# A change to a kernel

A Trainium2 kernel in raw Bass. Each change is traced through the code before it is run; then its result is given, and at the end why.

## The inputs

From the reference program:

~~~python
D_MODEL = 1024
BATCH = 1
SEQ = 512
DEPTH = 1
HEAD_DIM = 64
A_Q_HEADS = 8
A_KV_HEADS = 2
A_WINDOW = 128
B_GROUPS = ((128, 1), (512, 4), (2048, 16))
B_HEADS_PER_GROUP = 8
A_WIDTH = A_Q_HEADS * HEAD_DIM
B_WIDTH = B_HEADS_PER_GROUP * HEAD_DIM
N_BRANCHES = 2
N_BUCKETS = 32
MAX_DISTANCE = 1024
REL_HEADS = A_Q_HEADS + len(B_GROUPS) * B_HEADS_PER_GROUP
PROJ_SIZES = (A_WIDTH, A_KV_HEADS * HEAD_DIM, A_KV_HEADS * HEAD_DIM,
              len(B_GROUPS) * B_WIDTH, len(B_GROUPS) * B_WIDTH, len(B_GROUPS) * B_WIDTH,
              A_WIDTH, B_WIDTH, N_BRANCHES * D_MODEL)
IN_WIDTH = sum(PROJ_SIZES)
EPS = 1e-6
NEG_INF = -1e30
DEPTH_2 = 2
D_MIX = D_MODEL
A_HEADS = 4
A_WIDTH_2 = A_HEADS * HEAD_DIM
A_CHUNK = 128
B_HEADS = 8
B_DK = 64
B_DV = 64
B_WIDTH_2 = B_HEADS * B_DV
B_CONV = 4
B_CHUNK = 64
C_HEADS = 4
C_DK = 32
C_DV = 64
C_KEY = C_HEADS * C_DK
C_WIDTH = C_HEADS * C_DV
C_RANK = 16
C_TAU = 16.0
C_CHUNK = 64
D_FF = 2816
EPS_2 = 1e-5
def setup_inputs(seed=0):
    out = dict(first_inputs(seed))
    for name, value in second_inputs(seed + 1).items():
        if name != "x":
            out[name + "_2"] = value
    return out
def setup_inputs(seed=0):
    import zlib
    import numpy as np
    out = dict(_drawn_inputs(seed))
    spreads = {}
    factors = {'norm_gain': 8.0,
     'q_norm_a': 8.0,
     'k_norm_a': 8.0,
     'q_norm_b': 8.0,
     'k_norm_b': 8.0,
     'sink_a': 8.0,
     'b_merge': 8.0,
     'sgu_ln_g_2': 8.0,
     'sgu_ln_b_2': 58.326,
     'sgu_b_2': 3.52,
     'gdn_norm_g_2': 2.719,
     'gla_gate_up_2': 3.661,
     'gla_gate_b_2': 8.0,
     'gla_norm_g_2': 5.053}
    for name, (base, spread) in spreads.items():
        noise = np.random.default_rng([zlib.crc32(name.encode()), seed]).standard_normal(out[name].shape)
        drawn = base * np.exp(spread * noise) if base else spread * noise
        out[name] = jnp.asarray(drawn.astype(out[name].dtype))
    for name, factor in factors.items():
        out[name] = (out[name] * factor).astype(out[name].dtype)
    return out
~~~

## The kernel

This version passes the check below. Parts that the changes do not touch are left out, as marked.

~~~python
from contextlib import ExitStack
from itertools import chain
import numpy as np
import concourse.bass as bass
from concourse import mybir
F32 = mybir.dt.float32
F32R = mybir.dt.float32r
ALU = mybir.AluOpType
ACT = mybir.ActivationFunctionType
AXX = mybir.AxisListType.X
P = 128
TOK = 512
D = 1024
KT = D // P
# ... lines 15 to 20 left out
CH = 64
NCH = TOK // CH
PAIRS = 4
# ... lines 24 to 44 left out
MERGE0 = GATE0 + 4
BASE = MERGE0 + 12 + 4
TILES = 2 * MERGE0
UNITS = 128
# ... lines 49 to 68 left out
def v_tile(n):
    return max(j for j in range(2 * PROJ) if tile_kind(j) == ("v", 0 if n < 4 else n - n % 2))
def slots():
    steps = [(6, 7), (8, 9), (10, 11)] + [(12 + 3 * i, 13 + 3 * i, 14 + 3 * i) for i in range(13)]
    share, last = {}, {0: -5, 1: -5, 2: -4, 3: -3, 4: -2, 5: -1}
# ... lines 74 to 145 left out
CONST_AT, CONSTS = const_columns()
NC = CONSTS.shape[1]
# ... lines 148 to 152 left out
PAIR_DVE = 9
SIGNALS = {
    "mean_matrix_set": "1 / D is written",
    "apart_pe": "nobody waits for these three: such an increment stands between a wait and",
    "apart_dve": "an instruction that is to carry no wait of its own",
    "apart_pool": "(the same, on GpSimd)",
    "columns_set": "VectorE has set the constant columns",
    "consts_in": "constants",
    "bias_consts_in": "constants of the bias rows",
    "x_in0": "tiles 0 and 1 of the input",
# ... lines 163 to 168 stand in the diff
    "layer_params_in": "a layer's parameters",
    "spatial_params_in": "a layer's spatial gating parameters",
    "stored": "the output is in DRAM",
    "chunk_hi": "ScalarE has rounded a chunk to its hi part",
    "chunk_lo": "a chunk's lo part is written",
    "chunk_used": "TensorE is through with a chunk",
    "x_parts": "a tile of x's parts are written",
    "hidden_hi": "two hidden tiles' hi parts",
    "hidden_lo": "and their lo parts",
    "z_sum": "the running sum of z over tiles",
    "ln_shift": "the mean of the first four tiles",
    "ln_shifted": "a tile less that mean",
    "ln_square": "a shifted tile's square",
    "ln_square_sum": "added to the sum of squares",
# ... lines 183 to 188 stand in the diff
    "ln_std": "root by token",
    "ln_rstd": "1 / std over all partitions",
    "ln_centred": "a centred tile",
    "ln_scaled": "a tile times gain / std",
    "ln_x": "ScalarE has written a tile of x",
    "ln_hi": "its hi part",
    "conv_first": "first tap (ScalarE)",
    "conv_tap": "a further tap (VectorE)",
    "conv_silu": "silu of two tiles",
    "head_square": "squares of a tile",
    "head_ms": "mean squares of a group of tiles, by token",
# ... lines 200 to 204 left out
    "gla_pe": "TensorE: scores, keys by token, state increments, outputs",
    "gla_gate_act": "ScalarE: steps of the gates",
    "gla_half": "TensorE: scores, then outputs of the first two heads",
    "gla_keys": "keys by token",
    "gla_dve": "VectorE: gates, decayed q and k, states",
# ... lines 210 to 226 left out
    "sq_x": "square of a tile of x",
# ... lines 228 to 231 left out
    "h_tile_hi": "its hi part",
    "h_tile_lo": "its lo part",
# ... lines 234 to 294 left out
def program(nc, stream, pk, sg, consts, bias_consts, rel, p1, x_in, out):
    with ExitStack() as ctx:
# ... lines 297 to 300 left out
        def sb(name, kb, shape, dt=F32):
            return nc.alloc_sbuf_tensor_at(name, shape, dt, offset=OFS + int(kb * K1))
        OFS = (nc.sbuf_base + 31) // 32 * 32
        raw = sb("raw", 0, [P, 2, 2048])
        wh = sb("wh", 16, [P, 2, 2048], F32R)
        wl = sb("wl", 32, [P, 2, 2048], F32R)
        x = sb("x", 48, [P, KT, TOK])
        xh = sb("xh", 64, [P, KT, TOK], F32R)
        xl = sb("xl", 80, [P, KT, TOK], F32R)
# ... lines 310 to 318 left out
        const = sb("cst", 196, [P, NC])
# ... lines 320 to 324 left out
        pT = sb("pT", 136, [P, PAIRS, NCH, CH])
        LT = sb("LT", 144, [P, PAIRS, NCH, CH])
        Tm = sb("Tm", 152, [P, PAIRS, NCH, CH])
        TT = sb("TT", 160, [P, PAIRS, NCH, CH])
        tmp = sb("tmp", 168, [P, 6, TOK])
# ... lines 330 to 361 left out
        ps = nc.alloc_psum_tensor("ps", [P, 8, TOK], F32)
# ... lines 363 to 379 left out
        bsq = sb("bsq", 175.5, [P, 6, TOK])
# ... lines 381 to 383 left out
        mean_matrix = sb("fm", 128, [P, P])
        rms = sb("rms", 195.5, [P, 2, 4])
        bias_cst = sb("c2", 132, [P, 2048])
# ... lines 387 to 392 stand in the diff
        denominators = sb("std", 109, [P, 2, P])
        stat_terms = sb("stm", 110, [P, 4, P])
# ... lines 395 to 401 left out
        def C(name):
            a, w = CONST_AT[name]
            return const[:, a:a + w]
        sel = C("sel").rearrange("p (a b) -> p a b", a=PAIRS)
        seln = C("seln").rearrange("p (a b) -> p a b", a=2)
        head_mean2 = C("head_mean").rearrange("p (b i) -> p b i", b=2)[:, :, 0]
        def bc(v, n=NCH):
            return v.unsqueeze(1).to_broadcast([P, n, v.shape[1]])
        def col(v):
            return v.unsqueeze(2).to_broadcast([P, v.shape[1], CH])
        def chunks(v):
            return v.rearrange("p (c t) -> p c t", t=CH)
# ... lines 414 to 434 left out
        IN_CQK, IN_AU, IN_ROWS, IN_CV, IN_AV, IN_CR, IN_QKV, IN_Z = 0, 1, 2, 3, 4, 5, 6, 12
# ... lines 436 to 485 left out
        def between(l, pe, j, q):
# ... lines 487 to 495 left out
                pe.sem_inc(s["apart_pe"], 1)
# ... lines 497 to 521 left out
                pe.sem_inc(s["apart_pe"], 1)
# ... lines 523 to 527 left out
                pe.sem_inc(s["apart_pe"], 1)
# ... lines 529 to 534 left out
            if at in ((10, 2), (10, 3)):
                pe.wait_ge(*((s["gla_dve"], l * 16 + 16) if q == 2 else (s["gla_half"], l * 2 + 2)))
                two = (0, 1) if q == 2 else (2, 3)
# ... lines 538 to 550 left out
                pe.sem_inc(s["apart_pe"], 1)
# ... lines 552 to 557 left out
                pe.sem_inc(s["apart_pe"], 1)
# ... lines 559 to 563 left out
                pe.sem_inc(s["apart_pe"], 1)
# ... lines 565 to 585 left out
        def in_products_act(l, act, round_chunk):
            ac = nc.scalar
            into = {IN_AU: (au, ACT.Gelu_apprx_tanh), IN_AV: (av, ACT.Gelu_apprx_tanh), IN_CR: (cr, ACT.Silu)}
            for j in range(IN_Z):
# ... lines 590 to 592 left out
                if j in into:
                    dst, fn = into[j]
# ... lines 595 to 792 left out
        def mixer_pe(l, pe, chunk_q, out_early):
            te = nc.tensor
            d0 = l * PAIR_DVE * PAIRS
# ... lines 796 to 800 left out
                pe.sem_inc(s["apart_pe"], 1)
# ... lines 802 to 811 left out
                    pe.sem_inc(s["apart_pe"], 1)
# ... lines 813 to 821 left out
                pe.sem_inc(s["apart_pe"], 1)
# ... lines 823 to 847 left out
            pe.wait_ge(evac[0], n_evac(l, 0, OFF_IN) + IN_Z // 2 + 1)
            turned(1)
            pe.wait_ge(s["conv_silu"], l * 6 + 6)
            pe.sem_inc(s["apart_pe"], 1)
            by_token(vT, 0, V_BANK[0])
            first_t_done(0)
            z_tile(IN_Z + 1, 1)
# ... lines 855 to 858 left out
            pe.sem_inc(s["apart_pe"], 1)
            by_token(vT, 1, V_BANK[1])
            pe.wait_ge(evac[1], n_evac(l, 1, OFF_IN) + IN_Z // 2 + 1)
            pe.sem_inc(s["apart_pe"], 1)
            for pr in (2, 3):
                by_token(vT, pr, V_BANK[pr])
            for pr, ready in ((0, (s["pair_act"], l * 8 + 7)), (1, (s["pair_dve"], d0 + 3 * PAIR_DVE + 5)), (2, (s["pair_dve"], d0 + 3 * PAIR_DVE + 6)), (3, (s["pair_dve"], d0 + 3 * PAIR_DVE + 7))):
                pe.wait_ge(*ready)
                pe.sem_inc(s["apart_pe"], 1)
# ... lines 868 to 878 stand in the diff
                    for c in range(NCH):
                        for b in (0, 64):
                            mm = te.matmul(ps[b:b + 64, pr, c * CH:(c + 1) * CH], tmp[b:b + 64, pr, c * CH:(c + 1) * CH],
# ... lines 882 to 887 stand in the diff
                    pe.wait_ge(s["level_t"], l * LV_DVE + lev * 8 + (pr + 7 if last and pr >= 2 else 2 * pr + 6))
                    pe.sem_inc(s["apart_pe"], 1)
                    for a, (lt, rt) in enumerate(((TT, Xb), (Xb, TT))):
                        if a or not last:
                            for c in range(NCH):
                                for b in (0, 64):
# ... lines 894 to 900 stand in the diff
            pe.wait_ge(s["factored"], (l + 1) * 3 * PAIRS)
            pe.sem_inc(s["apart_pe"], 1)
# ... lines 903 to 914 left out
            for c in range(NCH):
                st = state[:, c % 2]
                pe.wait_ge(s["rec_state"], l * 9 + c + 1)
                pe.sem_inc(s["apart_pe"], 1)
# ... lines 919 to 923 left out
                    pe.sem_inc(s["apart_pe"], 1)
# ... lines 925 to 929 left out
                pe.sem_inc(s["apart_pe"], 1)
# ... lines 931 to 937 left out
        def mixer_act(l, act, round_chunk):
            ac = nc.scalar
            d0 = l * PAIR_DVE * PAIRS
# ... lines 941 to 947 left out
            def gate(j):
                p = j % 2
                act.wait_ge(s["chunk_used"], n + j + 1)
                ac.activation(zs[:, 2 * p:2 * p + 2, :], ps[:, 2 * p:2 * p + 2, :], ACT.Silu).then_inc(evac[p], 1)
            def by_token(dst, pr, m, bank):
                act.wait_ge(s["by_token_ps"], l * 8 + m + 1)
                ac.activation(dst[:, pr], chunks(ps[:, bank, :]), ACT.Copy).then_inc(s["by_token_sb"], 1)
            pair(0)
            gate(IN_Z)
            round_chunk(n + IN_Z + 2, 0)
# ... lines 958 to 960 left out
            gate(IN_Z + 1)
# ... lines 962 to 968 left out
            act.wait_ge(s["pair_dve"], d0 + PAIR_DVE * PAIRS)
            ac.activation(gtot[:, :, :], glast[:, :, :], ACT.Exp).then_inc(s["factor_act"], 1)
# ... lines 971 to 982 stand in the diff
            for c in range(NCH):
                act.wait_ge(s["rec_out"], l * 8 + c + 1)
                ac.activation(oT[:, :, c * CH:(c + 1) * CH], ps[:, 1 + c % 2, 0:256].rearrange("p (a t) -> p a t", t=CH), ACT.Copy).then_inc(s["rec_out_sb"], 1)
# ... lines 986 to 990 left out
        def mix_hi(l, act, tiles):
            act.wait_ge(s["chunk_used"], c_no(l, OFF_OUT))
            for k, src, name, n in tiles:
                act.wait_ge(s[name], l * {"spatial_done": 2, "delta_done": 4, "gla_done": 2}[name] + n)
                nc.scalar.activation(xh[:, k, :], src, ACT.Copy).then_inc(s["mixed_hi"], 1)
        def mix_rest(l, pool, tiles, n0):
            for m, (k, src) in enumerate(tiles):
                pool.wait_ge(s["mixed_hi"], l * 8 + n0 + m + 1)
                nc.gpsimd.tensor_tensor(xl[:, k, :], src, xh[:, k, :].bitcast(F32), ALU.subtract).then_inc(s["mixed_lo"], 1)
        def mixer_pool(l, pool):
            gp = nc.gpsimd
            for j in range(IN_Z):
                rest(pool, c_no(l, OFF_IN) + j + 2, j % 2)
                if j == 2:
                    pool.wait_ge(s["spatial_params_in"], l * 16 + 16)
                    gp.tensor_tensor(sgw, sgw, C("upper128").unsqueeze(1).to_broadcast([P, 4, P]), ALU.mult).then_inc(s["spatial_pool"], 1)
                if j == 6:
                    pool.wait_ge(s["spatial_dve"], l * 16 + 13)
                    gp.tensor_tensor(av[:, :, :], av[:, :, :], sgp[:, SG_G:SG_G + 256].unsqueeze(1).to_broadcast([P, 4, 256]), ALU.mult).then_inc(s["spatial_pool"], 1)
                    pool.wait_ge(s["spatial_pool"], l * 3 + 2)
                    gp.tensor_tensor(av[:, :, :], av[:, :, :], sgp[:, SG_B:SG_B + 256].unsqueeze(1).to_broadcast([P, 4, 256]), ALU.add).then_inc(s["spatial_pool"], 1)
            for pr in range(PAIRS):
# ... lines 1013 to 1022 stand in the diff
                    pool.wait_ge(s["level_x"], l * 20 + lev * 4 + pr + 1)
                    pool.sem_inc(s["apart_pool"], 1)
                    gp.tensor_tensor(chunks(tmp[:, pr, :]), LT[:, pr], bc(const[:, lev * 64 + a0:lev * 64 + a0 + 64]), ALU.mult).then_inc(s["level_l"], 1)
# ... lines 1026 to 1033 stand in the diff
                gp.tensor_tensor(bk[:, lev], kN[:, lev], by_token(bgN, lev), ALU.mult).then_inc(s["factored"], 1)
                gp.tensor_tensor(vN[:, lev], vN[:, lev], by_token(bN, lev), ALU.mult).then_inc(s["factored"], 1)
                pool.wait_ge(s["factored"], l * 3 * PAIRS + 3 * lev + 2)
                gp.tensor_tensor(kN[:, lev], kN[:, lev], by_token(kdN, lev), ALU.mult).then_inc(s["factored"], 1)
            masks(PAIRS)
            for j in (IN_Z, IN_Z + 1):
                rest(pool, c_no(l, OFF_IN) + j + 2, j % 2)
            mix_rest(l, pool, [(2 + pr, oT[:, pr, :]) for pr in range(PAIRS)], 4)
        def mixer_dve(l, dve):
            ve = nc.vector
            d0 = l * PAIR_DVE * PAIRS
            def first_t(pr):
                dve.wait_ge(s["pair_turned"], l * 4 + pr + 1)
                ve.tensor_tensor(Tm[:, pr], bc(C("eye64")), chunks(ps[:, TURNED[pr], :]), ALU.subtract).then_inc(s["pair_dve"], 1)
            for pr in range(PAIRS):
                late = pr > 0
                e0 = d0 + pr * PAIR_DVE - late
                a1 = l * 8 + pr * 2
                R, bR, kk, qk = (chunks(ps[:, m, :]) for m in (5, 6, 7, 4))
                def done(n):
                    dve.wait_ge(s["pair_dve"], e0 + n)
                dve.wait_ge(s["pair_ps"], l * 4 + pr + 1)
                ve.tensor_tensor(chunks(tmp[:, 0, :]), R, col(gN[:, :, pr]), ALU.subtract).then_inc(s["pair_dve"], 1)
                ve.tensor_copy(glast[:, :, pr], R[:, :, 63]).then_inc(s["pair_dve"], 1)
# ... lines 1058 to 1060 left out
                ve.tensor_scalar(tmp[:, 2, :], tmp[:, 0, :], 0.0, None, ALU.min).then_inc(s["pair_dve"], 1)
# ... lines 1062 to 1064 left out
                ve.tensor_tensor(qT[:, pr, :], qT[:, pr, :], tmp[:, 1, :], ALU.mult).then_inc(s["pair_dve"], 1)
                dve.wait_ge(s["pair_act"], a1 + 2)
                ve.tensor_tensor(pT[:, pr], qk, chunks(tmp[:, 2, :]), ALU.mult).then_inc(s["pair_dve"], 1)
                ve.tensor_tensor(chunks(tmp[:, 3, :]), chunks(tmp[:, 2, :]), bR, ALU.mult).then_inc(s["pair_dve"], 1)
                done(6 + late)
                ve.tensor_tensor(LT[:, pr], chunks(tmp[:, 3, :]), kk, ALU.mult).then_inc(s["pair_dve"], 1)
                done(7 + late)
                if pr >= 2:
                    dve.wait_ge(s["pair_pool"], (l * PAIRS + pr) * 2 - 2)
                ve.tensor_tensor(chunks(tmp[:, 4 + pr % 2, :]), LT[:, pr], bc(C("upT1")), ALU.mult).then_inc(s["pair_dve"], 1)
                if pr == 0:
# ... lines 1076 to 1085 stand in the diff
                for pr in range(PAIRS):
                    dve.wait_ge(s["level_tx"], l * 20 + lev * 4 + pr + 5)
                    for a, M in enumerate((Tm, TT)):
                        if a or not last:
                            ve.tensor_tensor(M[:, pr], M[:, pr], chunks(ps[:, 4 + 2 * (pr % 2) + a, :]), ALU.subtract).then_inc(s["level_t"], 1)
            with dve.Fori(0, 4) as lev:
                level(lev, False)
            level(4, True)
            for pr in range(PAIRS):
                dve.wait_ge(s["wu_ps"], l * 8 + 4 + pr + 1)
                ve.tensor_copy(u_own[:, pr, :, :], chunks(ps[:, 4 + pr, :])).then_inc(s["u_sb"], 1)
            dve.wait_ge(s["u_sb"], l * 4 + 4)
            for c in range(NCH):
# ... lines 1099 to 1101 left out
                ve.tensor_tensor(unew[:, :, :], u_own[:, :, c, :], ps[:, 0, 0:256].rearrange("p (a t) -> p a t", t=CH), ALU.add).then_inc(s["rec_unew"], 1)
# ... lines 1103 to 1116 left out
        def view(v, r):
            return v.rearrange("p (l r) -> p r l", r=r)
        def own(v, r):
            return v.rearrange("p (r l) -> p r l", r=r)
# ... lines 1121 to 1140 left out
        def rest(pool, n, p):
            pool.wait_ge(s["chunk_hi"], n + 1)
            pool.wait_ge(s["chunk_lo"], n)
            nc.gpsimd.tensor_tensor(wl[:, p, :], raw[:, p, :], wh[:, p, :].bitcast(F32), ALU.subtract).then_inc(s["chunk_lo"], 1)
        def block1_pool(pool):
# ... lines 1146 to 1152 stand in the diff
            for o in range(2):
                pool.dma_start(bias_dram[2 * o:2 * o + 2].rearrange("g h r -> (g h) r"), bias_rows[0:16, o, :]).then_inc(s["bias_dram"], 16)
            pool.wait_ge(s["bias_dram"], 32)
            def toeplitz(g, dst, m):
                src = bass.AP(bias_dram_t, g * 8 * 512, [[1, P], [512, 8], [1, m]])
                return pool.dma_start(dst[:, :, 0:m], src)
# ... lines 1159 to 1166 stand in the diff
            for pr in range(PAIRS):
                pool.wait_ge(s["y_weighted"], 4 * pr + 4)
                gp.tensor_tensor(group_out[:, 1, pr, :], group_out[:, 1, pr, :], group_out[:, 2, pr, :], ALU.add).then_inc(s["y_sum"], 1)
                pool.wait_ge(s["y_sum"], 2 * pr + 1)
                gp.tensor_tensor(group_out[:, 1, pr, :], group_out[:, 1, pr, :], group_out[:, 3, pr, :], ALU.add).then_inc(s["y_sum"], 1)
                for b in range(2):
                    k = 2 * pr + b
                    pool.wait_ge(s["y_hi"], k + 1)
                    gp.tensor_tensor(yl[:, 4 * b + pr, :], group_out[:, b, pr, :], yh[:, 4 * b + pr, :].bitcast(F32), ALU.subtract).then_inc(s["y_lo"], 1)
            for f in range(4):
                pool.wait_ge(s["merge_hi"], f + 1)
                gp.tensor_tensor(merge_l[:, 2 * f:2 * f + 2, :], merge[:, 4, :, :], merge_h[:, 2 * f:2 * f + 2, :].bitcast(F32), ALU.subtract).then_inc(s["merge_lo"], 1)
            for k in range(KT):
# ... lines 1180 to 1185 stand in the diff
                act.wait_ge(landed[p], 16)
                ac.activation(wh[:, p, :], raw[:, p, :], ACT.Copy).then_inc(s["chunk_hi"], 1)
            act.wait_ge(s["columns_set"], 4)
# ... lines 1189 to 1204 stand in the diff
                act.wait_ge(s["chunk_used"] if t else s["tile_done"], c + 1)
                src = ps[:, j % 2, :]
                if kind == "v":
                    w, col = VW[ORDER[a // 4]], v_col(a)
                    ac.activation(vg[:, 2 * t:2 * t + 2, col:col + w], src[:, 0:2 * w].rearrange("p (a b) -> p a b", a=2), ACT.Copy).then_inc(s["tile_copied"], 1)
                elif kind == "z":
                    if a == 6:
                        act.wait_ge(s["qk_normed"], len(QK))
                    ac.activation(gate_tile(a), src, ACT.Copy).then_inc(s["tile_copied"], 1)
                else:
                    m, r = QK.index(j), VIEW[ORDER[a // 4]]
                    if m >= 2:
                        act.wait_ge(s["qk_ms"], m - 1)
                    if kind == "q":
                        ac.activation(back(bsq[:, m % 2, :]), tiled(src, r), ACT.Square).then_inc(s["qk_square"], 1)
                        ac.activation(back(qg[:, q_slot(a), :]), tiled(src, r), ACT.Copy).then_inc(s["tile_copied"], 1)
                    else:
                        ac.activation(own(bsq[:, m % 2, :], r), view(src, r), ACT.Square).then_inc(s["qk_square"], 1)
                        ac.activation(own(kg[:, k_slot(a), :], r), view(src, r), ACT.Copy).then_inc(s["tile_copied"], 1)
# ... lines 1224 to 1228 left out
            for q in range(-2, SLOTS + 3):
# ... lines 1230 to 1252 left out
                                      accum_out=prob_sum[:, g, c:c + 1]).then_inc(s["att_probs"], 1)
                if q >= 0 and q in NORM_AT:
                    root(NORM_AT.index(q))
# ... lines 1256 to 1261 stand in the diff
            ac.activation(zg_far[:, :, :], zg_far[:, :, :], ACT.Silu).then_inc(s["gate_silu"], 1)
            def y_parts(pr):
                for b in range(2):
                    act.wait_ge(s["y_gated"], 2 * pr + b + 1)
                    ac.activation(yh[:, 4 * b + pr, :], group_out[:, b, pr, :], ACT.Copy).then_inc(s["y_hi"], 1)
            n = MERGE0
            for m, (kind, f, b) in enumerate(MERGE):
                p = n % 2
                for pr in {0: (0,), 1: (1,), 2: (2, 3)}.get(m, ()):
                    y_parts(pr)
                act.wait_ge(s["chunk_used"], n + 1)
# ... lines 1273 to 1279 left out
                round_chunk(n + 2, p)
                if kind == "w":
                    act.wait_ge(s["merge_step"], 2 * f + 2)
                    ac.activation(merge_h[:, 2 * f:2 * f + 2, :], merge[:, 4, :, :], ACT.Copy).then_inc(s["merge_hi"], 1)
                n += 1
            for j in range(4):
                p = n % 2
                act.wait_ge(evac[p], (n - MERGE0) // 2 + 1)
                for t in range(2):
                    k = 2 * j + t
                    ac.activation(xh[:, k, :], x[:, k, :], ACT.Copy).then_inc(s["x1_hi"], 1)
                round_chunk(n + 2, p)
                n += 1
        def out_pair(act, n):
            g = ORDER[n // 4]
            act.wait_ge(s["att_values"], 8 * n + 8)
# ... lines 1296 to 1301 stand in the diff
            ve.tensor_scalar(cols[:, 5:6], params1[:, P1_SINK:P1_SINK + 1], -1.0, None, ALU.mult).then_inc(s["columns_negated"], 1)
            dve.wait_ge(s["rms_x"], 1)
            ve.reciprocal(rms[:, 1, :], rms[:, 0, :]).then_inc(s["rrms_x"], 1)
            dve.wait_ge(s["rrms_wide"], 1)
            for k in range(KT):
# ... lines 1307 to 1319 stand in the diff
            def normed(m):
                kind, a = tile_kind(QK[m])
                first = a < 4
                dve.wait_ge(s["qk_rstd"], 2 * m + 2)
                dve.wait_ge(s["tile_copied"], QK[m] + 1)
                dst = qg[:, q_slot(a), :] if kind == "q" else kg[:, k_slot(a), :]
                if kind == "q":
                    f = cols[:, 3:4] if first else cols[:, 4:5]
                else:
                    f = params1[:, P1_QN + 1:P1_QN + 2] if first else params1[:, P1_QN + 3:P1_QN + 4]
                ve.scalar_tensor_tensor(out=dst, in0=dst, scalar=f, in1=bsq[:, 2 + m % 2, :], op0=ALU.mult, op1=ALU.mult).then_inc(s["qk_normed"], 1)
# ... lines 1331 to 1409 left out
            for m, (kind, f, b) in enumerate(MERGE):
                p = n % 2
                if kind == "w":
                    dve.wait_ge(s["chunk_used"], n + 1)
                    dve.wait_ge(evac[0], MERGE.index(("gate", f, 0)) // 2 + 1)
                    dve.wait_ge(evac[1], MERGE.index(("gate", f, 0)) // 2 + 1)
# ... lines 1416 to 1423 left out
                    ve.tensor_tensor(merge[:, 4, :, :], merge[:, 4, :, :], merge[:, g0 + 1, :, :], ALU.add).then_inc(s["merge_step"], 1)
                    dve.wait_ge(s["merge_step"], 2 * f + 2)
                if m >= 2:
                    rest_chunk(n + 2, p)
                n += 1
# ... lines 1429 to 1445 stand in the diff
                mm = te.matmul(ps[:, 7, t * P:(t + 1) * P], rms[:, 1, t:t + 1].to_broadcast([P, P]), C("ident"), start=True, stop=True)
            mm.then_inc(s["rrms_wide"], 1)
# ... lines 1448 to 1453 left out
            def begin(n):
                pe.wait_ge(s["chunk_lo"], n + 1)
                if n >= MERGE0 + 2:
                    pe.wait_ge(evac[n % 2], (n - MERGE0) // 2)
            def features(n, kk, rh, rl, dst, w0, width, block):
                p = n % 2
                steps = [(w, r, k) for k in range(kk) for w, r in ((wh, rh), (wh, rl), (wl, rh))]
                for m, (w, r, k) in enumerate(steps):
                    mm = te.matmul(dst, w[:, p, w0 + k * block:w0 + k * block + P], r(k), start=(m == 0), stop=(m == len(steps) - 1))
                return mm
# ... lines 1464 to 1470 stand in the diff
                        if k == KT - 1:
                            mm.then_inc(s["chunk_used"] if t else s["tile_done"], 1)
            def tokens(v, r, t):
# ... lines 1474 to 1479 stand in the diff
                    p = c % 2
                    kind, a = tile_kind(j)
                    if t == 0:
                        pe.wait_ge(s["chunk_lo"], c + 1)
                    pe.wait_ge(s["tile_copied"], j - 1)
                    if j - 2 in QK:
# ... lines 1486 to 1496 stand in the diff
                                    yield end
                    else:
                        for k in range(KT):
                            for m, (w_, x_) in enumerate(((wh, xh), (wh, xl), (wl, xh))):
                                mm = te.matmul(ps[:, j % 2, :], w_[:, p, 256 * k + P * t:256 * k + P * t + P], x_[:, k, :], start=(k == 0 and m == 0), stop=(k == KT - 1 and m == 2))
                                end = k == KT - 1 and m == 2
                                if end:
                                    mm.then_inc(s["chunk_used"] if t else s["tile_done"], 1)
                                yield end
            def head_mean(m):
# ... lines 1507 to 1509 left out
                te.matmul(ps[:, norm_bank(m), :], C("head_mean"), bsq[:, m % 2, :], start=True, stop=True).then_inc(s["qk_ms"], 1)
            def statistics():
                pe.wait_ge(s["qk_std"], len(QK))
                pe.wait_ge(s["att_logits"], UNITS)
                pe.wait_ge(s["att_probs"], UNITS)
                pe.wait_ge(s["stat_pad"], 2)
                pe.sem_inc(s["apart_pe"], 1)
                for kind, src in enumerate((maxima, sums_of)):
                    for g in range(4):
                        for i in range(4):
                            dst = ps[32 * i:32 * i + 32, 4 + kind, g * P:(g + 1) * P]
# ... lines 1521 to 1538 left out
            for q in range(SLOTS + 2):
                if q >= 2:
                    two = (2 * q - 4, 2 * q - 3)
# ... lines 1542 to 1557 left out
                if 1 <= q < SLOTS + 1:
                    two = (2 * q - 2, 2 * q - 1)
# ... lines 1560 to 1571 left out
                if q < SLOTS:
                    two = (2 * q, 2 * q + 1)
# ... lines 1574 to 1606 left out
            for m, (kind, f, b) in enumerate(MERGE):
# ... lines 1608 to 1614 left out
                else:
# ... lines 1616 to 1619 left out
                    for b in range(2):
                        for t in range(2):
                            dst = ps[:, (2 * p if b == 0 else 4 + 2 * (f % 2)) + t, :]
# ... lines 1623 to 1658 left out
        def _(pool):
            gp = nc.gpsimd
# ... lines 1661 to 1687 left out
        def _(act):
            ac = nc.scalar
            def round_chunk(n, p):
                act.wait_ge(landed[p], (n - p) * 8 + 16)
                act.wait_ge(s["chunk_used"], n - 1)
                ac.activation(wh[:, p, :], raw[:, p, :], ACT.Copy).then_inc(s["chunk_hi"], 1)
# ... lines 1694 to 1705 left out
            def squares(l, w, tiles, evicted=None):
# ... lines 1707 to 1786 left out
        def _(dve):
            ve = nc.vector
            def rest_chunk(n, p):
                dve.wait_ge(s["chunk_hi"], n + 1)
                ve.tensor_tensor(wl[:, p, :], raw[:, p, :], wh[:, p, :].bitcast(F32), ALU.subtract).then_inc(s["chunk_lo"], 1)
# ... lines 1792 to 1925 left out
                add_tiles((s["chunk_used"], n_out + OUTP), 7, 1, evac[1])
# ... lines 1927 to 1938 left out
        def _(pe):
# ... lines 1940 to 1976 left out
            def chunk_n(l, off, i, p):
                n = c_no(l, off) + i
                pe.wait_ge(s["chunk_lo"], n + 1)
                for t in range(4):
                    steps = [(xx, w, k) for k in range(KT) for xx, w in ((xh, wh), (xl, wh), (xh, wl))]
                    dst = ps[:, 2 * p + t // 2, 256 * (t % 2):256 * (t % 2) + 256]
# ... lines 1983 to 2091 left out
            pe.sem_inc(s["level_x"], 4)
# ... lines 2093 to 2103 left out
                pe.sem_inc(s["apart_pe"], 1)
# ... lines 2105 to 2119 left out
                        pe.sem_inc(s["apart_pe"], 1)
# ... lines 2121 to 2165 left out
                pe.sem_inc(s["apart_pe"], 1)
# ... lines 2167 to 2211 left out
def first_chunks(a):
# ... lines 2213 to 2216 left out
    def two(a, i, b, j):
# ... lines 2218 to 2267 left out
~~~

## The check

Each version is built for the chip and then run in the instruction-level simulator with its race detector on. The run must end, and the outputs must be finite and agree with the reference within bounds. A version can fail by a data race, a semaphore race, a deadlock, NaN or inf, wrong values, a read of memory that it has not written, or a refusal by the build. The simulator fills memory that was never written with NaN and refuses most reads of bytes that still belong to an earlier tile.

## Change 1, to the kernel above

~~~diff
--- before.py
+++ after.py
@@ -163,6 +163,8 @@
     "x_in1": "tiles 2 and 3",
     "x_in2": "tiles 4 and 5",
     "x_in3": "tiles 6 and 7",
+    "rms_columns": "mean squares by token",
+    "h_low": "the lo part of a tile of h that VectorE makes",
     "rrms_wide": "the reciprocals over all partitions",
     "rel_in": "relative position table",
     "first_params_in": "first block's parameters",
@@ -183,6 +185,9 @@
     "out_tile": "tiles 2 and 3, then 4 and 5, then 6 of the mixer's product are in PSUM",
     "out_early_x": "tile 4, then tile 6 is added to x",
     "ln_mean": "mean of the shifted tiles, over all partitions",
+    "side_hi": "a hi part of h with the tokens of one residue side by side, in x's place",
+    "side_lo": "the same of a lo part, in the place of two groups' outputs",
+    "x_again": "x loaded once more, for the residual",
     "half_hi": "ScalarE has rounded the first half of the chunk after a norm",
     "ln_columns": "mean and mean square by token",
     "ln_column": "VectorE's steps on these columns",
@@ -387,6 +392,8 @@
         bias_rows = sb("brow", 146, [P, 2, TOK])
         rel_table = sb("relb", 154, [P, 32])
         h_new = sb("hb", 155, [P, 4, TOK])
+        side_h = sb("xsh", 48, [P, KT, TOK], F32R)
+        side_l = sb("xsl", 140, [P, 3, KT, 256], F32R)
         stat_exps = sb("ste", 104, [P, 4, P])
         stat_factors = sb("stf", 106, [P, 4, P])
         shared = sb("sgl", 108, [P, 2, P])
@@ -868,11 +875,13 @@
                 by_token(kT, pr, K_BANK[pr])
             pe.wait_ge(s["by_token_sb"], l * 8 + 2)
             turned(3)
-            pe.wait_ge(s["pair_dve"], d0 + PAIR_DVE * PAIRS)
+            pe.wait_ge(s["pair_dve"], d0 + PAIR_DVE * PAIRS - 1)
             pe.wait_ge(s["by_token_sb"], l * 8 + 4)
             pe.sem_inc(s["apart_pe"], 1)
-            def level(lev, last):
+            def level(lev, last, first=False):
                 for pr in range(PAIRS):
+                    if first and pr == 1:
+                        pe.wait_ge(s["pair_dve"], d0 + PAIR_DVE * PAIRS)
                     pe.wait_ge(s["level_l"], l * 20 + lev * 4 + pr + 1)
                     pe.wait_ge(s["level_t"], l * LV_DVE + lev * 8 + 2 * pr + 1)
                     pe.sem_inc(s["apart_pe"], 1)
@@ -882,6 +891,8 @@
                                            Tm[b:b + 64, pr, c, :], start=True, stop=True)
                     mm.then_inc(s["level_x"], 1)
                 for pr in range(PAIRS):
+                    if first and pr == 3:
+                        pe.wait_ge(s["pair_pool"], l * 2 * PAIRS + 7)
                     if pr < 2:
                         pe.wait_ge(s["by_token_sb"], l * 8 + 6 + 2 * pr)
                     pe.wait_ge(s["level_x_sb"], l * 20 + lev * 4 + pr + 1)
@@ -894,7 +905,8 @@
                                     mm = te.matmul(ps[b:b + 64, 4 + 2 * (pr % 2) + a, c * CH:(c + 1) * CH], lt[b:b + 64, pr, c, :],
                                                    rt[b:b + 64, pr, c, :], start=True, stop=True)
                     mm.then_inc(s["level_tx"], 1)
-            with pe.Fori(0, 4) as lev:
+            level(0, False, True)
+            with pe.Fori(1, 4) as lev:
                 level(lev, False)
             level(4, True)
             pe.wait_ge(s["level_t"], l * LV_DVE + 8 + LV_DVE)
@@ -971,12 +983,15 @@
             ac.activation(egN[:, :, :], gN[:, :, :], ACT.Exp).then_inc(s["factor_act"], 1)
             act.wait_ge(s["factor_dve"], l * 2 + 1)
             ac.activation(kdN[:, :, :], kdN[:, :, :], ACT.Exp).then_inc(s["factor_act"], 1)
-            round_chunk(n + IN_Z + 3, 1)
-            with act.Fori(0, 5) as lev:
+            def level(lev):
                 for pr in range(PAIRS):
                     act.wait_ge(s["level_x"], l * 20 + lev * 4 + pr + 5)
                     act.wait_ge(s["level_tx"], l * 20 + lev * 4 + pr + 1)
                     ac.activation(Xb[:, pr, :, :], chunks(ps[:, pr, :]), ACT.Copy).then_inc(s["level_x_sb"], 1)
+            level(0)
+            round_chunk(n + IN_Z + 3, 1)
+            with act.Fori(1, 5) as lev:
+                level(lev)
             for pr in range(PAIRS):
                 act.wait_ge(s["wu_ps"], l * 8 + pr + 1)
                 ac.activation(nwT[:, pr, :, :], chunks(ps[:, pr, :]), ACT.Copy, scale=-1.0).then_inc(s["w_sb"], 1)
@@ -1013,10 +1028,13 @@
                 d0 = l * PAIR_DVE * PAIRS + pr * PAIR_DVE
                 if pr == 3:
                     mix_rest(l, pool, ((0, au[:, 0, :]), (1, au[:, 1, :]), (6, cr[:, 0, :]), (7, cr[:, 1, :])), 0)
-                pool.wait_ge(s["pair_dve"], d0 + 5)
-                gp.tensor_tensor(pT[:, pr], pT[:, pr], bc(C("upper64")), ALU.mult).then_inc(s["pair_pool"], 1)
+                if pr < 3:
+                    pool.wait_ge(s["pair_dve"], d0 + 5)
+                    gp.tensor_tensor(pT[:, pr], pT[:, pr], bc(C("upper64")), ALU.mult).then_inc(s["pair_pool"], 1)
                 pool.wait_ge(s["pair_dve"], d0 + 8)
                 gp.tensor_tensor(TT[:, pr], bc(C("eye64")), chunks(tmp[:, 4 + pr % 2, :]), ALU.subtract).then_inc(s["pair_pool"], 1)
+                if pr == 3:
+                    gp.tensor_tensor(pT[:, pr], pT[:, pr], bc(C("upper64")), ALU.mult).then_inc(s["pair_pool"], 1)
             a0 = CONST_AT["upT2"][0]
             def masks(lev):
                 for pr in range(PAIRS):
@@ -1026,8 +1044,9 @@
             def by_token(v, pr):
                 return v[:, :, pr].unsqueeze(2).to_broadcast([P, NCH, CH])
             for lev in range(PAIRS):
-                masks(lev)
-                if lev == 0:
+                if lev:
+                    masks(lev)
+                else:
                     pool.wait_ge(s["by_token_sb"], l * 8 + 8)
                     pool.wait_ge(s["factor_dve"], l * 2 + 2)
                     pool.wait_ge(s["factor_act"], l * 3 + 3)
@@ -1076,10 +1095,18 @@
                     dve.wait_ge(s["head_normed"], l * NORMED + 10)
                     for a in range(2):
                         ve.tensor_tensor(cr[:, a, :], cr[:, a, :], oA[:, a, :], ALU.mult).then_inc(s["gla_done"], 1)
+            first = CONST_AT["upT2"][0]
+            def mask(pr):
+                dve.wait_ge(s["level_x"], l * 20 + pr + 1)
+                ve.tensor_tensor(chunks(tmp[:, pr, :]), LT[:, pr], bc(const[:, first:first + 64]), ALU.mult).then_inc(s["level_l"], 1)
+            mask(0)
+            mask(1)
             first_t(PAIRS - 1)
             ve.memset(state[:, 0], 0.0).then_inc(s["rec_state"], 1)
             k0 = l * 2
             ve.tensor_tensor(kdN[:, :, :], glast[:, :, :], gN[:, :, :], ALU.subtract).then_inc(s["factor_dve"], 1)
+            mask(2)
+            mask(3)
             dve.wait_ge(s["factor_act"], l * 3 + 2)
             ve.tensor_tensor(bgN[:, :, :], bN[:, :, :], egN[:, :, :], ALU.mult).then_inc(s["factor_dve"], 1)
             def level(lev, last):
@@ -1146,7 +1173,7 @@
             gp = nc.gpsimd
             pool.dma_start(rel_table[0:32, :], rel).then_inc(s["rel_in"], 16)
             pool.dma_start(params1[:, :], p1).then_inc(s["first_params_in"], 16)
-            for k in range(KT):
+            for k in H_POOL:
                 pool.wait_ge(s["h_tile_hi"], k + 1)
                 gp.tensor_tensor(xl[:, k, :], h_new[:, k % 4, :], xh[:, k, :].bitcast(F32), ALU.subtract).then_inc(s["h_tile_lo"], 1)
             pool.wait_ge(s["bias_row"], 2)
@@ -1159,8 +1186,17 @@
             toeplitz(0, bias_wide, 384).then_inc(s["bias_wide"], 16)
             toeplitz(2, bias_near, P).then_inc(s["bias_near"], 16)
             toeplitz(3, bias_far, P).then_inc(s["bias_far"], 16)
-            for n in range(2, MERGE0 + 2):
+            last_v = v_tile(UNITS // 8 - 1) // 2
+            for n in range(3, MERGE0 + 2):
                 rest(pool, n, n % 2)
+                for k in {3: range(6), 4: range(6, KT)}.get(n, ()):
+                    pool.wait_ge(s["h_tile_lo"], KT)
+                    gp.tensor_copy(side_l[:, 0:3:2, k, :].rearrange("p a (b l) -> p a b l", b=2),
+                                   xl[:, k, :].bitcast(F32).rearrange("p (l a b) -> p a b l", a=2, b=2)).then_inc(s["side_lo"], 1)
+                if n == last_v + 2:
+                    pool.wait_ge(s["chunk_used"], last_v + 1)
+                    for m in range(2):
+                        pool.dma_start(x[:, 4 * m:4 * m + 4, :], x_in[:, 4 * m:4 * m + 4, :]).then_inc(s["x_again"], 16)
                 if n == 8:
                     pool.wait_ge(s["att_logits"], 32)
                     toeplitz(1, bias_wide, 384).then_inc(s["bias_wide"], 16)
@@ -1180,6 +1216,9 @@
                 pool.wait_ge(s["x1_hi"], k + 1)
                 gp.tensor_tensor(xl[:, k, :], x[:, k, :], xh[:, k, :].bitcast(F32), ALU.subtract).then_inc(s["x_parts"], 1)
         X_SLOT = (0, 1, 3, 5)
+        H_DVE, H_POOL = (2, 4, 6), (0, 1, 3, 5, 7)
+        def h_low_done(k):
+            return (s["h_low"], H_DVE.index(k) + 1) if k in H_DVE else (s["h_tile_lo"], H_POOL.index(k) + 1)
         def block1_act(act, round_chunk):
             ac = nc.scalar
             def first_chunk(p):
@@ -1189,16 +1228,21 @@
             ac.activation(exp_root[:, :], cols[:, 0:1], ACT.Sqrt)
             for k in range(KT):
                 act.wait_ge(s[f"x_in{k // 2}"], 16)
-                if k >= 4:
-                    act.wait_ge(s["ms_x"], k - 3)
-                ac.activation(bsq[:, X_SLOT[k % 4], :], x[:, k, :], ACT.Square).then_inc(s["sq_x"], 1)
-            act.wait_ge(s["ms_x"], KT)
+                if k >= 5:
+                    act.wait_ge(s["ms_x"], k - 4)
+                ac.activation(bsq[:, X_SLOT[k % 4] if k else 2, :], x[:, k, :], ACT.Square).then_inc(s["sq_x"], 1)
+            act.wait_ge(s["rms_columns"], 1)
             ac.activation(rms[:, 0, :], ps[:, 5, 0:4], ACT.Sqrt, bias=eps_col("eps_l2")).then_inc(s["rms_x"], 1)
             first_chunk(0)
             for k in range(KT):
                 act.wait_ge(s["h_tile"], k + 1)
                 ac.activation(xh[:, k, :], h_new[:, k % 4, :], ACT.Copy).then_inc(s["h_tile_hi"], 1)
             first_chunk(1)
+            act.wait_ge(s["h_tile_hi"], KT)
+            def side(k):
+                ac.activation(own(side_h[:, k, :], 4), view(xh[:, k, :].bitcast(F32), 4), ACT.Copy).then_inc(s["side_hi"], 1)
+            for k in range(4):
+                side(k)
             def copy_out(j):
                 c, t = divmod(j, 2)
                 kind, a = tile_kind(j)
@@ -1256,6 +1300,9 @@
                 for j in done:
                     if j % 2:
                         round_chunk(j // 2 + 2, j // 2 % 2)
+                if q == -2:
+                    for k in range(4, KT):
+                        side(k)
             act.wait_ge(s["tile_copied"], TILES)
             for i in range(3):
                 ac.activation(zg[:, 2 * i:2 * i + 2, :], zg[:, 2 * i:2 * i + 2, :], ACT.Silu).then_inc(s["gate_silu"], 1)
@@ -1296,6 +1343,11 @@
             nc.scalar.activation(tiled(group_out[:, g, n % 4, :], VIEW[g]), back(ps[:, 7, :]), ACT.Copy).then_inc(s["att_out"], 1)
         def block1_dve(dve, rest_chunk):
             ve = nc.vector
+            for k in range(1, KT):
+                dve.wait_ge(s["sq_x"], k + 1)
+                if k > 1:
+                    dve.wait_ge(s["ms_x"], k - 1)
+                ve.tensor_tensor(bsq[:, 2, :], bsq[:, 2, :], bsq[:, X_SLOT[k % 4], :], ALU.add).then_inc(s["ms_x"], 1)
             dve.wait_ge(s["first_params_in"], 16)
             ve.tensor_scalar(cols[:, 3:4], params1[:, P1_QN:P1_QN + 1], -0.125, None, ALU.mult).then_inc(s["columns_negated"], 1)
             ve.tensor_scalar(cols[:, 4:5], params1[:, P1_QN + 2:P1_QN + 3], -0.125, None, ALU.mult).then_inc(s["columns_negated"], 1)
@@ -1307,13 +1359,17 @@
                 if k == 2:
                     rest_chunk(0, 0)
                 if k >= 4:
-                    dve.wait_ge(s["h_tile_lo"], k - 3)
+                    dve.wait_ge(*h_low_done(k - 4))
                 ve.scalar_tensor_tensor(out=h_new[:, k % 4, :], in0=x[:, k, :], scalar=params1[:, k:k + 1], in1=ps[:, 7, :], op0=ALU.mult, op1=ALU.mult).then_inc(s["h_tile"], 1)
+                if k - 1 in H_DVE:
+                    dve.wait_ge(s["h_tile_hi"], k)
+                    ve.tensor_tensor(xl[:, k - 1, :], h_new[:, (k - 1) % 4, :], xh[:, k - 1, :].bitcast(F32), ALU.subtract).then_inc(s["h_low"], 1)
             rest_chunk(1, 1)
             dve.wait_ge(s["bias_ps"], 1)
             for o in range(2):
                 ve.scalar_tensor_tensor(out=bias_rows[0:16, o, :], in0=ps[0:16, 4 + 2 * o, :], scalar=-1.0, in1=bias_cst[0:16, 1024 + 512 * o:1536 + 512 * o],
                                         op0=ALU.mult, op1=ALU.add).then_inc(s["bias_row"], 1)
+            rest_chunk(2, 0)
             def rstd_of(m, c0, c1):
                 dve.wait_ge(s["qk_std"], m + 1)
                 ve.reciprocal(bsq[:, 2 + m % 2, c0:c1], bsq[:, 2 + m % 2, c0:c1]).then_inc(s["qk_rstd"], 1)
@@ -1429,17 +1485,18 @@
             for j in range(4):
                 p = n % 2
                 dve.wait_ge(s["chunk_used"], n + 1)
+                dve.wait_ge(s["x_again"], 32)
                 ve.tensor_tensor(x[:, 2 * j:2 * j + 2, :], x[:, 2 * j:2 * j + 2, :], ps[:, 2 * p:2 * p + 2, :], ALU.add).then_inc(evac[p], 1)
                 rest_chunk(n + 2, p)
                 n += 1
         def block1_pe(pe):
             te = nc.tensor
             pe.wait_ge(s["mean_matrix_set"], 1)
-            for k in range(KT):
-                pe.wait_ge(s["sq_x"], k + 1)
-                for t in range(4):
-                    mm = te.matmul(ps[:, 5, t:t + 1], bsq[:, X_SLOT[k % 4], t * P:(t + 1) * P], mean_matrix[:, 0:1], start=(k == 0 and t == 0), stop=(k == KT - 1 and t == 3))
-                mm.then_inc(s["ms_x"], 1)
+            pe.wait_ge(s["ms_x"], KT - 1)
+            pe.sem_inc(s["apart_pe"], 1)
+            for t in range(4):
+                mm = te.matmul(ps[:, 5, t:t + 1], bsq[:, 2, t * P:(t + 1) * P], mean_matrix[:, 0:1], start=(t == 0), stop=(t == 3))
+            mm.then_inc(s["rms_columns"], 1)
             pe.wait_ge(s["consts_in"], 16)
             pe.wait_ge(s["rrms_x"], 1)
             for t in range(4):
@@ -1464,7 +1521,7 @@
             def h_first():
                 pe.wait_ge(s["chunk_lo"], 1)
                 for k in range(KT):
-                    pe.wait_ge(s["h_tile_lo"], k + 1)
+                    pe.wait_ge(*h_low_done(k))
                     for t in range(2):
                         for a, (w, r) in enumerate(((wh, xh), (wh, xl), (wl, xh))):
                             mm = te.matmul(ps[:, t, :], w[:, 0, 256 * k + P * t:256 * k + P * t + P], r[:, k, :], start=(k == 0 and a == 0), stop=(k == KT - 1 and a == 2))
@@ -1474,6 +1531,12 @@
                 if r == 1:
                     return v[:, t * P:(t + 1) * P]
                 return view(v, r)[:, t, :]
+            def value_parts(a, r, k, t):
+                if r == 1:
+                    return tokens(xh[:, k, :], 1, t), tokens(xl[:, k, :], 1, t)
+                if a // 4 == 1:
+                    return side_h[:, k, t * P:(t + 1) * P], side_l[:, t // 2 * 2, k, t % 2 * P:(t % 2 + 1) * P]
+                return side_h[:, k, t * P:(t + 1) * P], tokens(xl[:, k, :], r, t)
             def h_tiles():
                 for j in range(2, TILES):
                     c, t = divmod(j, 2)
@@ -1486,11 +1549,15 @@
                         pe.wait_ge(s["qk_square"], QK.index(j - 2) + 1)
                     if kind == "v":
                         w, r = VW[ORDER[a // 4]], VIEW[ORDER[a // 4]]
+                        if r == 4:
+                            pe.wait_ge(s["side_hi"], KT)
+                            pe.wait_ge(s["side_lo"], KT)
                         for tt in (2 * t, 2 * t + 1):
                             dst = ps[:, j % 2, w * (tt % 2):w * (tt % 2) + w]
                             for k in range(KT):
-                                for m, (x_, w_) in enumerate(((xh, wh), (xl, wh), (xh, wl))):
-                                    mm = te.matmul(dst, tokens(x_[:, k, :], r, tt), w_[:, p, k * w:(k + 1) * w], start=(k == 0 and m == 0), stop=(k == KT - 1 and m == 2))
+                                hi, lo = value_parts(a, r, k, tt)
+                                for m, (x_, w_) in enumerate(((hi, wh), (lo, wh), (hi, wl))):
+                                    mm = te.matmul(dst, x_, w_[:, p, k * w:(k + 1) * w], start=(k == 0 and m == 0), stop=(k == KT - 1 and m == 2))
                                     end = tt % 2 == 1 and k == KT - 1 and m == 2
                                     if end:
                                         mm.then_inc(s["chunk_used"] if t else s["tile_done"], 1)
~~~

### Trace

1. The hunks in order.
 - Signals: `rms_columns`, `h_low`, `side_hi`, `side_lo`, `x_again`.
 - Buffers: `side_h` at 48 KiB (in x's place), `side_l` at 140 KiB, shape [P, 3, KT, 256].
 - `mixer_pe`: level 0 peeled off, the wait on `pair_dve` split, a wait on `pair_pool` added.
 - `mixer_act`: level 0 peeled, `round_chunk(n + IN_Z + 3, 1)` moved behind it.
 - `mixer_pool`: pT product of pair 3 moved after TT; `masks(0)` dropped.
 - `mixer_dve`: four `mask(pr)` steps on `level_l`.
 - `block1_pool`: low parts only for `H_POOL`; loop starts at n = 3; `side_lo` copies; `x_again` DMAs.
 - `block1_act`: square slots, `rms_columns`, `side(k)`.
 - `block1_dve`: running sum on `ms_x`, `h_low` steps, `rest_chunk(2, 0)`, `x_again` wait.
 - `block1_pe`: one mean product, `h_low_done` waits, `value_parts`.

2. Square sum. Can a square be overwritten before it is added? ScalarE writes k = 0 to slot 2 and k = 1, 2, 3 to slots 1, 3, 5; k = 4 takes slot 0, unused so far. k = 5 takes slot 1 after `ms_x` ≥ 1, which is the add of k = 1; k = 7 takes slot 5 after `ms_x` ≥ 3. VectorE's add of k waits for `sq_x` ≥ k + 1 and, from k = 2, for `ms_x` ≥ k - 1, its own previous add. Increments: 7, and TensorE waits for `KT - 1` = 7. ScalarE's root waits for `rms_columns` ≥ 1. This closes.

3. Low parts of h. `H_DVE = (2, 4, 6)` and `H_POOL = (0, 1, 3, 5, 7)`. GpSimd's loop is `for k in H_POOL`, each trip ending in `.then_inc(s["h_tile_lo"], 1)`: five increments, final value 5. VectorE increments `h_low` in trips k = 3, 5, 7 of its loop, final value 3.

4. Consumers through `h_low_done`. VectorE at k = 4 waits for tile 0, `h_tile_lo` ≥ 1; k = 5 for tile 1, ≥ 2; k = 6 for tile 2, `h_low` ≥ 1, made in its own trip 3; k = 7 for tile 3, `h_tile_lo` ≥ 3. TensorE at tile 7 waits for `h_tile_lo` ≥ 5, the last value produced. Trip 3's low part waits for `h_tile_hi` ≥ 3, which needs `h_tile` ≥ 3, already issued. No cycle here.

5. Chunk 2's low part. `rest_chunk(2, 0)` on VectorE waits for `chunk_hi` ≥ 3. ScalarE's `round_chunk` for n = 2 waits for `chunk_used` ≥ 1, so slot 0 of `wh` and `wl` is free. GpSimd's `rest(pool, 3, 1)` waits for `chunk_hi` ≥ 4 and `chunk_lo` ≥ 3; VectorE's chunks 0, 1 and 2 give exactly 3. That wait can be met, and the low part of chunk 3 raises `chunk_lo` to 4.

6. Directly after it at n = 3, before k = 0 of `range(6)`, GpSimd meets `pool.wait_ge(s["h_tile_lo"], KT)`. `KT = D // P` = 1024 // 128 = 8. Does anything carry `h_tile_lo` from 5 to 8? The printed increments are those of step 3 alone. VectorE's three low parts go to `h_low`.

7. Could a left-out line add three? Before the change the GpSimd loop ran over `range(KT)` and gave 8 on its own; VectorE waited for `k - 3` and TensorE for `k + 1` on that same count, one value per tile. An extra increment elsewhere that could land ahead of a counted one would have upset those waits as completion markers. The new wait equals the old total of 8, while the loop that supplied it now gives 5. The printed lines leave the value at 5.

8. What stands behind the wait? GpSimd runs its queue in order, so neither the `side_lo` copies nor `rest(pool, 4, 0)` is issued. `side_lo` stays at 0 and `chunk_lo` stops where its printed producers leave it. TensorE's `h_tiles` waits for `chunk_lo` ≥ c + 1 at each new chunk, so chunk 4 never starts; a value tile of r = 4 also waits for `side_lo` ≥ `KT`. ScalarE then stops at `tile_copied` and VectorE at its later statistics. None of these can raise `h_tile_lo`, so the stall is permanent. The Trainium skill's hang page gives an unsatisfiable semaphore wait as a usual cause of a kernel-level hang.

9. Overlaps met before that point. `side_h` covers x. ScalarE's first `side(k)` follows `h_tile_hi` ≥ 8, whose last trip waited for `h_tile` ≥ 8, so all VectorE reads of x for h are done. `side_l` plane 0 spans 140 to 148 KiB, and `bias_rows` starts at 146; k = 6 and 7 would land there, but GpSimd waited for `bias_dram` ≥ 32 beforehand. Plane 2 spans 156 to 164 and meets `h_new` at 155 to 163; the copies come after the wait that never passes.

10. Build side. `side_l[:, 0:3:2, k, :]` split into b and l is three free dimensions on both sides, SBUF only, legal for GpSimd, which the Trainium skill's PSUM page bars from PSUM alone. `side_l` takes 3 × 8 × 256 × 4 = 24576 bytes, 140 to 164 KiB. `H_POOL` is a closure name assigned after `def block1_pool`, as `X_SLOT` is; the call site is left out.

11. The mixer hunks, briefly. VectorE's masks give `level_l` 1 to 4 in place of `masks(0)`. In pair 3, TT becomes the seventh `pair_pool` step and pT the eighth; TensorE waits for `l * 2 * PAIRS + 7` before using TT of pair 3. In the printed order these belong to the mixer layers, while the stall is in the first block, whose output x they need.

12. Forecast: the deciding line is GpSimd's wait for 8 on a count whose printed increments end at 5, certain on every schedule and reached early in the first block. The earlier accesses traced above close, so the run is expected to stop with GpSimd, then TensorE, ScalarE and VectorE, waiting for ever.

Verdict before the run: it deadlocks (chance of passing: 3 in 100).

### Result

The version deadlocked.

~~~text
DeadlockException: Deadlock detected!
simulate(): machine quiescent with 12 timeline(s) still parked — deadlock:
  The program has branches, so an instruction said to be still to come may never run.
  Core 0: PL is stuck at I-209 (TensorCopy, kernel.py:1194): h_tile_lo (Sem187) is 5 and must be >= 8. Everything found on this core that adds to it has run; PL I-197 (TensorTensor, kernel.py:1178) is the last in program order.
  Core 0: PE is stuck at I-5796 (EventSemaphore, just before kernel.py:1568): chunk_lo (Sem124) is 4 and must be >= 5. PL I-222 (TensorTensor, kernel.py:1171) would add 1, but comes 7 instructions after I-209, where PL is stuck; 69 more instructions would add to it.
  Core 0: ACT is stuck at I-918 (Activation, kernel.py:1343): att_values (Sem208) is 6 and must be >= 8. PE I-5812 (Matmult, kernel.py:1621) would add 1, but comes 15 instructions af
~~~

## Trying a fix

Step 6 found this fault: GpSimd's I-209 at line 1194 needs `h_tile_lo` at 8, while the five trips over `H_POOL` leave it at 5. A repair can await both producers, `h_tile_lo` for `H_POOL` and `h_low` for `H_DVE`, since the copies read all tiles of `xl`.

~~~diff
--- before.py
+++ after.py
@@ -1191,5 +1191,6 @@
                 rest(pool, n, n % 2)
                 for k in {3: range(6), 4: range(6, KT)}.get(n, ()):
-                    pool.wait_ge(s["h_tile_lo"], KT)
+                    pool.wait_ge(s["h_tile_lo"], len(H_POOL))
+                    pool.wait_ge(s["h_low"], len(H_DVE))
                     gp.tensor_copy(side_l[:, 0:3:2, k, :].rearrange("p a (b l) -> p a b l", b=2),
                                    xl[:, k, :].bitcast(F32).rearrange("p (l a b) -> p a b l", a=2, b=2)).then_inc(s["side_lo"], 1)
~~~

Both new waits can be met: five GpSimd and three VectorE increments, all before chunk 2's low part. The second also orders the copies after VectorE's last read of `h_new`, which plane 2 of `side_l` overlaps. The remaining risk lies behind the old stall: `side_l` against the groups' outputs, the reload of x over `side_h`, and the mixer's changed order, none yet run. The printed waits cover them as far as they can be traced. Chance of passing: 85 in 100.

The patched version passed the check.

The run confirms that both waits are met and that nothing behind the old stall fails this check; it was not run on a chip. The patch cures the fault, adds no order that `rest` at n = 3 had not already brought, and gives up no part of the change. The forecast's cover for `side_l` against the groups' outputs, for the reload of x and for the mixer's changed order leans partly on left-out lines. The mixer hunks passed only as part of this version.

## Why change 1 failed

A wait for a count must not ask for more than its increments can reach; the rule comes from the code and the message. Before the change the loop over `range(KT)` supplied one increment per tile, so every printed wait on that semaphore lay within its total.

A chip would hang too: the Trainium skill's page on debugging hangs lists an unsatisfiable set of semaphore waits among the usual causes.

The trace in hindsight. Step 6 decided it, with step 3's count of five; both hold.

Step 8 is false in "ScalarE then stops at `tile_copied`": the message has ScalarE waiting for `att_values`, 6 where 8 are needed. The same step's "VectorE at its later statistics" was a guess, and the shown message does not name VectorE's place. Its forecast that chunk 4 never starts is confirmed.

Step 7 rested partly on left-out lines; the message's statement that everything found that adds to the semaphore has run closes that doubt.

To carry over. When part of a loop's work moves to another engine with its own semaphore, recount the old semaphore's total and compare it with every wait on it, including waits added by the same change.
